# A change to a kernel

A Trainium2 kernel in raw Bass. Each change is traced through the code before it is run; then its result is given, and at the end why.

## The inputs

From the reference program:

~~~python
D_MODEL = 2048
BATCH = 1
SEQ = 256
DEPTH = 2
HEAD_DIM = 64
EPS = 1e-6
NEG = -1e30
A_WIDTH = D_MODEL // 2
A_BLOCKS = 16
A_BLOCK = A_WIDTH // A_BLOCKS
CONV_WIDTH = 4
RG_C = 8.0
B_HEADS = (D_MODEL // 2) // HEAD_DIM
B_WIDTH = B_HEADS * HEAD_DIM
DILATION_PAIRS = ((128, 1), (512, 4), (2048, 16))
EVEN_IN = 2 * A_WIDTH + 3 * B_WIDTH
EVEN_MIX = A_WIDTH + B_WIDTH
C_HEADS = D_MODEL // (2 * HEAD_DIM)
C_QK = HEAD_DIM
C_V = 2 * HEAD_DIM
ODD_IN = C_HEADS * (4 * C_QK + C_V)
ODD_MIX = C_HEADS * C_V
Q_BLOCK = 128
ROPE_THETA = 500000.0
ROT_DIM = HEAD_DIM // 4
D_FF = -(-8 * D_MODEL // (3 * 256)) * 256
N_EVEN = (DEPTH + 1) // 2
N_ODD = DEPTH // 2
kernel_name = "hybrid_rglru_dilated_diffattn_encoder"
~~~

The reference program's inputs, by name, type and shape:

~~~text
x: float32 [1, 256, 2048]
norm_mix_pre: float32 [2, 2048]
norm_mix_post: float32 [2, 2048]
norm_ffn_pre: float32 [2, 2048]
norm_ffn_post: float32 [2, 2048]
ev_w_in: float32 [1, 2048, 5120]
ev_conv_w: float32 [1, 4, 1024]
ev_conv_b: float32 [1, 1024]
ev_w_r: float32 [1, 2, 16, 64, 64]
ev_b_r: float32 [1, 2, 1024]
ev_w_i: float32 [1, 2, 16, 64, 64]
ev_b_i: float32 [1, 2, 1024]
ev_lam: float32 [1, 2, 1024]
ev_w_out: float32 [1, 2048, 2048]
od_w_in: float32 [1, 2048, 6144]
od_lam_q1: float32 [1, 64]
od_lam_k1: float32 [1, 64]
od_lam_q2: float32 [1, 64]
od_lam_k2: float32 [1, 64]
od_subln: float32 [1, 128]
od_w_out: float32 [1, 2048, 2048]
ffn_w_gate: float32 [2, 2048, 5632]
ffn_w_up: float32 [2, 2048, 5632]
ffn_w_down: float32 [2, 5632, 2048]
~~~

## The kernel

This version passes the check below. Parts that the changes do not touch are left out, as marked.

~~~python
import math
from contextlib import ExitStack
import numpy as np
import concourse.bass as bass
from concourse import mybir
F32 = mybir.dt.float32
F32R = mybir.dt.float32r
BF16 = mybir.dt.bfloat16
ALU = mybir.AluOpType
ACT = mybir.ActivationFunctionType
AX = mybir.AxisListType
P = 128
T = 256
NT = T // P
D = 2048
KC = 512
KT = KC // P
NC = D // KC
EPS = 1e-6
NEG = -1e30
HD = 64
SCALE = HD ** -0.5
# ... lines 23 to 28 left out
CV = 2 * HD
# ... lines 30 to 40 left out
RG_X = 6
# ... lines 42 to 47 left out
class Task:
    def __init__(self, kind, b=0, layer=None, slot=None, passes=(0, 3), src=None, what=None, g=0, t=0, c=0, i=0,
                 n=0, u=0, s=0, head=0, head_free=0, v_group=0, evac=None):
        self.kind, self.b, self.layer = kind, b, layer
# ... lines 52 to 55 left out
        self.head, self.head_free, self.v_group, self.evac = head, head_free, v_group, evac
# ... lines 57 to 61 left out
        self.u, self.n, self.first, self.last, self.layer = u, n, first, last, layer
# ... lines 63 to 67 left out
ENTRIES = ("P1B", "P1A", "d0", "P5A", "d1", "P5B", "P6A", "P6B", "P3B",
# ... lines 69 to 95 left out
        self.layer, self.j, self.index, self.first = layer, j, index, j == 0
# ... lines 97 to 109 left out
class Part:
    def __init__(self, layer=0, tasks=None, bodies=None, tail=None):
        self.layer, self.tasks, self.bodies, self.tail = layer, tasks, bodies, tail
# ... lines 113 to 116 left out
    return u + 1 + min(lead, 1 + max(u, 0) // 2)
class Plan:
    def __init__(self):
        self.u = self.n = self.e = self.m = self.heads = self.ropes = 0
        self.stats = self.squares = self.updates = self.xm = 0
        self.y_gains, self.y_counts = {"pool": 0, "dve": 0}, {}
        self.source = {}
        self.ready, self.read, self.pt, self.parts = {}, {}, {}, []
        self.stat, self.update, self.squared, self.y_gained = {}, {}, {}, {}
        self.bodies = 0
        self.place, self.after, self.heads_of, self.head_units, self.x_read, self.wholes, self.last_body = {}, {}, [], [], [], {}, []
        self.last_ups = []
    def slot(self, w, kg, n, first, last, **where):
        self.u += 1
        return Slot(self.u - 1, kg, n, first, last, w, **where)
def mixer_slots(plan, layer):
    slots, evacs, b = [], {}, 2 * layer
    def unit(w, kg, cb, region, first, last):
        slots.append(plan.slot(w, kg, plan.n, first, last, cb=cb, region=region, layer=layer))
# ... lines 136 to 145 left out
        task = Task(layer=layer, b=b, **what)
# ... lines 147 to 152 left out
    for i, (what, g, cb) in enumerate(order):
# ... lines 154 to 159 left out
        head_free = plan.heads + HEADS_OF_GROUP * (g - 1) if g >= 2 else 0
# ... lines 161 to 168 left out
    for (what, g), evac in evacs.items():
        if what != "v":
            for t in range(NT):
                if (what, g) == ("xr", 0):
                    slots[evac.s + 1].mid.append(Task("T", b, layer, src=what, g=g, t=t, evac=evac))
                else:
                    put(evac.s + 1 + (what in ("q", "k")), kind="T", src=what, g=g, t=t, evac=evac)
    starts = [evacs["v", g].s + 1 + 2 * (layer == 0 and g == 0) for g in range(groups)]
    if layer == 1:
        starts[0] = evacs["k", 0].s + 3
    for s in range(len(slots)):
        for kind, lag in (("s0", 0), ("pt", 1), ("pv", 2), ("s", 0)):
            for g, start in enumerate(starts):
                i = s - start - lag
                if 0 <= i < HEADS_OF_GROUP:
                    task = put(s, kind=kind, g=g, i=i, n=plan.heads + HEADS_OF_GROUP * g + i, v_group=evacs["v", g].n)
                    if kind == "pt" and layer == 1:
                        slots[s].early.append(Task("difference", n=task.n))
    for g, start in enumerate(starts):
        kg = g + 2 if layer == 0 else g
        last_head = plan.heads + HEADS_OF_GROUP * (g + 1) - 1
        if layer == 1:
            put(start + HEADS_OF_GROUP + 1, kind="heads", g=g)
            slots[start + HEADS_OF_GROUP + 2].early.append(Task("heads_scale", g=g))
        for t in range(NT):
# ... lines 194 to 196 left out
            task = Task("T", b, layer, src="tok", g=kg, t=t, head=last_head)
            slots[s].post.insert(t if kg == 2 else len(slots[s].post), task)
    plan.heads += HEADS_OF_GROUP * groups
# ... lines 200 to 218 left out
        put(s, kind="zero_keys", i=i)
# ... lines 220 to 270 left out
        return next(i for i, task in enumerate(tasks) if task.kind == kind and task.u == u)
# ... lines 272 to 279 left out
def boundary(b, before, after):
    update, turn, square = boundary_tasks(b)
    add, y_square, rms_y, y_gain = y_tasks(b)
    s0, s1, s2, s3 = before
    a0, a1, a2, a3, a4, a5 = after
    u = s0.u
    tasks = half(s0, 0, [hi(u + 3)]) + half(s0, 1) + half(s1, 0, [lo(u + 2)], [hi(u + 4), add(s0, 1)])
    tasks += half(s1, 1, [], [lo(u + 3)]) + [add(s1, 0), y_square(s1, 0), hi(u + 5), add(s0, 0)] + half(s2, 0)
    tasks += [y_gain(1, 0, "dve"), lo(u + 4), add(s2, 0)] + half(s3, 0, [y_square(s0, 0)], [y_gain(0, 0, "dve")])
    tasks += [y_square(s2, 0), add(s3, 0), y_square(s3, 0), y_gain(2, 0), rms_y(0)] + half(s2, 1, [], [add(s1, 1)])
    tasks += [y_square(s0, 1), update(0, 0), add(s2, 1), hi(u + 6), lo(u + 5)]
    tasks += half(s3, 1, [turn(0, 0), y_square(s1, 1)])
    tasks += [add(s3, 1), update(1, 0), y_gain(0, 1, "dve"), y_gain(1, 1), y_square(s2, 1), y_square(s3, 1), rms_y(1), update(0, 1)]
# ... lines 293 to 303 left out
def last_boundary(b, before):
    update, turn, square = boundary_tasks(b)
    add, y_square, rms_y, y_gain = y_tasks(b)
    s0, s1, s2, s3 = before
    u = s0.u
    tasks = half(s0, 0) + [hi(u + 3), lo(u + 2)] + half(s1, 0) + [add(s0, 0), y_square(s0, 0), y_gain(0, 0)]
    tasks += half(s2, 0) + [add(s1, 0), y_square(s1, 0), y_gain(1, 0)] + half(s0, 1)
    tasks += [add(s2, 0), y_square(s2, 0), y_gain(2, 0), lo(u + 3), add(s0, 1), y_square(s0, 1), y_gain(0, 1)]
    tasks += half(s1, 1) + [add(s1, 1), y_square(s1, 1), y_gain(1, 1)] + half(s3, 0) + half(s2, 1)
    tasks += [add(s3, 0), y_square(s3, 0), rms_y(0), y_gain(3, 0, "dve"), add(s2, 1), y_square(s2, 1)]
    tasks += [update(0, 0), update(1, 0), Task("store", c=0, n=2, t=0), update(2, 0), update(3, 0), Task("store", c=2, n=2, t=0)]
    tasks += half(s3, 1) + [add(s3, 1), y_square(s3, 1), y_gain(2, 1, "dve"), rms_y(1), y_gain(3, 1, "dve")]
# ... lines 316 to 318 left out
def with_early_loads(tasks, body):
    ready = max(i for i, task in enumerate(tasks)
                if task.kind == "y_gain" and task.what == "pool" or task.kind == "T" and task.g == 1 and task.t == 1)
    early = [Task("early_load", src=body, what=name) for name in EARLY[:2]]
    return tasks[:ready + 1] + early + tasks[ready + 1:]
def number(plan, tasks):
    for task in tasks:
        if task.kind == "T":
            task.e = plan.e
            plan.e += 1
            if task.src != "x":
                plan.read["tok" if task.src == "tok" else "stage", task.t] = task.e
            key = {"x": ("x", task.b), "tok": ("y", task.layer)}.get(task.src, (task.src, task.layer))
            plan.ready[(*key, task.g, task.t)] = task.e
            plan.source[(*key, task.g, task.t)] = task
            if task.src == "tok":
                task.m = plan.m
                plan.m += 1
            if task.src == "x":
                task.m = plan.xm
                task.update = plan.update.get((task.b, task.g, task.t))
                plan.xm += KT
        elif task.kind == "pt":
            task.e = plan.e
            plan.e += 1
            plan.pt[task.n] = task.e
        elif task.kind in ("rms_x", "rms_y"):
            task.stat, task.sq = plan.stats, plan.squares
            plan.stat[task.kind, task.b, task.t] = plan.stats
            plan.stats += 1
        elif task.kind in ("square", "y_square"):
            task.sq, task.update = plan.squares, plan.update.get((task.b, task.c, task.t))
# ... lines 351 to 359 left out
        if task.kind in ("evac", "silu"):
# ... lines 361 to 367 left out
        if task.kind in ("evac", "update", "pv", "s", "silu", "gate_up"):
            task.tok_free = [plan.read.get(("tok", t)) for t in range(NT)]
            task.stage_free = [plan.read.get(("stage", t)) for t in range(NT)]
        if task.kind == "s":
            task.prev_pt = plan.pt.get(task.n - 1)
# ... lines 373 to 385 left out
def make_plan():
    plan, before = Plan(), None
    for layer in range(2):
        slots = mixer_slots(plan, layer)
        plan.heads_of.append(plan.heads)
        n_gate, n_up = plan.n, plan.n + 1
        head = [plan.slot(w, kg, n, kg == 0, kg == NC - 1, layer=layer)
                for kg in range(NC) for w, n in (("gate", n_gate), ("up", n_up))]
        for b, part in ((2 * layer, slots), (2 * layer + 1, head)):
            for slot in part:
                slot.b = b
        head[-2].post.append(Task("silu", 2 * layer + 1, n=n_gate, u=head[-2].u))
        head[-1].post.append(Task("gate_up", n=n_gate, u=head[-1].u))
        bodies = [Body(layer, j, plan.bodies + j, plan.u + len(ENTRIES) * j, 0, 0, n_gate)
                  for j in range(NF - 1)]
        for body, after in zip(bodies, bodies[1:]):
            body.next, after.prev = after, body
        plan.head_units.append([slot.u for slot in head])
        plan.last_ups.append(head[-1].u)
        plan.bodies += NF - 1
        plan.last_body.append(plan.bodies - 1)
# ... lines 407 to 416 left out
        plan.x_read.append((max(task.sq for task in tasks if task.kind == "square" and task.b == b) + 1,
                            max(task.e for task in turns) + 1))
        for task in turns:
            if task.g >= 2:
                plan.wholes[task.e] = len(plan.wholes) + 1
        plan.parts.append(Part(layer, tasks=tasks))
# ... lines 423 to 427 left out
        plan.parts.append(Part(layer, bodies=bodies, tail=Tail(plan.e, plan.m)))
# ... lines 429 to 433 left out
        before = [plan.slot("down", 0, plan.n - NC + cb, True, True, cb=cb, region="y", layer=layer) for cb in range(NC)]
# ... lines 435 to 439 left out
    plan.parts.append(Part(tasks=tasks))
# ... lines 441 to 450 left out
        plan.place[key] = Place(buf, count[buf], [wait[:2] for wait in free[buf]])
# ... lines 452 to 466 left out
        for task in part.tasks or ():
# ... lines 468 to 481 left out
def trunk(nc, x, norm_mix_pre, norm_mix_post, norm_ffn_pre, norm_ffn_post,
# ... lines 483 to 485 left out
    plan = make_plan()
# ... lines 487 to 490 left out
    with ExitStack() as ctx:
        def sb(name, shape, dt=F32):
            return ctx.enter_context(nc.sbuf_tensor(name, shape, dt))
        def sem(name):
            return ctx.enter_context(nc.semaphore(name))
# ... lines 496 to 500 left out
        h_hi = sb("h_hi", [P, D // P, T], F32R)
        h_lo = sb("h_lo", [P, D // P, T], F32R)
        y_hi = sb("y_hi", [P, 2 * KT, T], F32R)
        y_lo = sb("y_lo", [P, 2 * KT, T], F32R)
        tok = sb("tok", [P, NT, KC])
        stage = sb("stage", [P, NT, KC])
        with ExitStack() as attention:
            vb = [attention.enter_context(nc.sbuf_tensor(f"vb{i}", [P, NT, KC], F32)) for i in range(2)]
            kz = attention.enter_context(nc.sbuf_tensor("kz", [P, KT, 2, T], F32))
# ... lines 510 to 512 left out
        queries = sb("queries", [P, 2, KT, T])
        prob = sb("prob", [P, 2, T])
        probT = sb("probT", [P, 2, T])
        packed = probT[:, 0, 0:P]
        logc = sb("logc", [P, NT, T])
# ... lines 518 to 522 left out
        rot = sb("rot", [P, 2, KC // HD, ROT])
# ... lines 524 to 528 left out
        rgx = sb("rgx", [P, (RG_X - 2) * T])
# ... lines 530 to 534 left out
        left_hi = {"S1A": y_hi[:, KT:2 * KT, 0:P], "S2A": y_hi[:, KT:2 * KT, P:T], "S3B": h_hi[:, 0:KT, P:T], "S4B": h_hi[:, 2 * KT:3 * KT, P:T]}
        left_lo = {"S1A": y_lo[:, KT:2 * KT, 0:P], "S2A": y_lo[:, KT:2 * KT, P:T], "S3B": h_lo[:, 0:KT, P:T], "S4B": h_lo[:, 2 * KT:3 * KT, P:T]}
# ... lines 537 to 539 left out
        spare = [prob[:, :, :].rearrange("p a b -> p (a b)"), probT[:, :, :].rearrange("p a b -> p (a b)"), rgx[:, 0:KC], rgx[:, KC:2 * KC]]
# ... lines 541 to 545 left out
        rg_x = [gq[:, 1024 + T * i:1024 + T * (i + 1)] for i in range(2)]
        rg_x += [rgx[:, T * i:T * (i + 1)] for i in range(RG_X - 2)]
# ... lines 548 to 550 left out
        for flat_buf in (qT[1][:, :, :].rearrange("p k t -> p (k t)"), kz_flat[:, KT * T:2 * KT * T]):
# ... lines 552 to 555 left out
        geluT = flat[:, 0:AT * T].rearrange("p (i t) -> p i t", i=AT)
        ss_y, ss_x = small[:, 0:8].rearrange("p (t c) -> p t c", t=2), small[:, 8:16].rearrange("p (t c) -> p t c", t=2)
        var_y, var_x, rstd_y, rstd_x = small[:, 16:18], small[:, 18:20], small[:, 20:22], small[:, 22:24]
        mx, nmx = small[:, 24:26], small[:, 26:28]
        den = [small[:, 28 + 2 * i:30 + 2 * i] for i in range(2)]
        rden = small[:, 32:34]
        nlam, lam_e, lam_s = small[:, 34:35], small[:, 36:38], small[:, 38:40]
        sub_ss, sub_var, sub_r = small[:, 40:48], small[:, 48:56], small[:, 56:64]
        minus_half = small[:, 64:72]
# ... lines 565 to 572 stand in the diff
        xT_in = [None] + [sem(f"xT_in{c}") for c in range(1, NC)]
        x0_hi = sem("x0_hi")
        xT_hi = sem("xT_hi")
        xT_lo = sem("xT_lo")
        first_hi = sem("first_hi")
        first_lo = sem("first_lo")
        hi_done = sem("hi_done")
# ... lines 580 to 603 left out
        s_done = sem("s_done")
        max_part = sem("max_part")
        nmx_done = sem("nmx_done")
        s_free = sem("s_free")
        exp_done = sem("exp_done")
        att_part = sem("att_part")
        att_done = sem("att_done")
        pv_done = sem("pv_done")
# ... lines 612 to 617 left out
        o_done = sem("o_done")
# ... lines 619 to 678 left out
        def region_of(task):
            t = task.t
            if task.src == "x" or task.g >= 2:
                kt = KT * (task.g if task.src == "x" else task.g - 2)
# ... lines 683 to 688 left out
        def _(sp):
# ... lines 690 to 724 left out
            def load_parameters():
# ... lines 726 to 731 left out
                for i, src in enumerate((od_lam_q1, od_lam_k1, od_lam_q2, od_lam_k2)):
                    sp.dma_start(lqk[:, HD * i:HD * (i + 1)], src[0].partition_broadcast(P)).then_inc(par_in, 16)
                sp.dma_start(sub_gain[:, :], od_subln[0].partition_broadcast(P)).then_inc(par_in, 16)
                sp.dma_start(logc[:, :, :], log_count.rearrange("(t p) k -> p t k", p=P)).then_inc(par_in, 16)
# ... lines 736 to 752 left out
            def block_load(body, name):
                cols, rows = slice((body.j + 1) * KC, (body.j + 2) * KC), slice(body.j * KC, (body.j + 1) * KC)
# ... lines 755 to 760 left out
            def load_slot(slot):
                block = NF - 1 if slot.w == "down" else slot.kg
                rows = slice(block * KC, (block + 1) * KC)
# ... lines 764 to 814 left out
        def _(act):
            def tile_hi(kt):
                act.activation(h_hi[:, kt, :], xT[:, kt, :], ACT.Copy, scale=pre[:, 0, kt:kt + 1]).then_inc(xT_hi, 1)
# ... lines 818 to 842 left out
            def square(task):
# ... lines 844 to 855 left out
                act.activation(junk[:, :], src[:, task.t, c * KC:(c + 1) * KC], ACT.Square,
                               accum_out=sums[:, task.t, c:c + 1]).then_inc(sq_done, 1)
# ... lines 858 to 860 left out
            def evac(task):
                slot, n = task.n % 2, task.n
                for t in range(NT):
# ... lines 864 to 866 left out
                    if task.what == "v":
                        if task.head_free:
                            act.wait_ge(o_done, task.head_free)
# ... lines 870 to 875 left out
                    act.activation(dst, acc[slot][t][:, :], func, scale=rstd_x[:, t:t + 1]).then_inc(acc_free[slot][t], 1)
            def input_hi(task):
                act.wait_ge(tp_done, task.e + 1)
                dst = region_of(task)[0]
                for k in range(KT):
                    kt = KT * task.g + k
                    act.activation(dst[:, k, :], input_tile(task.e, k), ACT.Copy,
                                   scale=pre[:, task.b, kt:kt + 1]).then_inc(x_hi, 1)
                    if k % 2 and task.e in plan.wholes:
                        for j in (k - 1, k):
                            kt = KT * task.g + j
                            ins = act.activation(yacc[:, task.t, kt * P:(kt + 1) * P], input_tile(task.e, j), ACT.Copy,
                                                 scale=pre[:, task.b, kt:kt + 1])
                        ins.then_inc(whole_done, 1)
            def transposed(task):
# ... lines 891 to 893 left out
                if task.src == "tok":
# ... lines 895 to 902 left out
                else:
                    if task.evac.head_free:
                        act.wait_ge(o_done, task.evac.head_free)
# ... lines 906 to 912 left out
            def keys_transposed(task):
                t0, src = task.t * P, tp[task.e % 2]
                act.wait_ge(keys_zero, 2 * task.layer + min(task.g, 1) + 1)
                for m in range(2):
                    rows = slice(HD * m, HD * (m + 1))
                    ins = act.activation(keys[task.g % 2][rows, :, m, t0:t0 + P], src[rows, :, :], ACT.Copy)
                ins.then_inc(tp_free[task.e % 2], 1)
            def softmax(task):
                n = task.n
                act.wait_ge(nmx_done, n + 1)
# ... lines 923 to 936 stand in the diff
                n = task.n
                act.wait_ge(tp_done, task.e + 1)
                if n:
                    act.wait_ge(pv_done, n)
                flat_tp = tp[task.e % 2][:, :, :].rearrange("p a b -> p (a b)")
                flat_pt = probT[:, :, :].rearrange("p a b -> p (a b)")
                cols = 2 * T if task.layer == 0 else T
                act.activation(flat_pt[:, 0:cols], flat_tp[:, 0:cols], ACT.Copy).then_inc(tp_free[task.e % 2], 1)
            def values(task):
                if task.layer == 1:
                    hd, t = task.i // 2, task.i % 2
                    act.wait_ge(o_done, task.n + 1)
# ... lines 949 to 952 left out
                    act.activation(probT[:, 1, 0:CV], tok[:, t, hd * CV:(hd + 1) * CV], ACT.Square,
                                   accum_out=sub_ss[:, task.i:task.i + 1]).then_inc(sub_sq, 1)
            def parameters(i):
                if i == 0:
                    act.wait_ge(par_T, 1)
                    act.activation(par[:, :], sc[:, :, :].rearrange("p a b -> p (a b)")[:, 0:PAR], ACT.Copy).then_inc(par_sb, 1)
                elif i == 1:
                    act.wait_ge(prep_v, 1)
                    act.activation(poly[:, 0, :], poly[:, 1, :], ACT.Exp, scale=-1.0).then_inc(prep_a, 1)
                    act.wait_ge(prep_v, 4)
                    act.activation(lam_e, lam_s, ACT.Exp).then_inc(prep_a, 1)
            def gates(i):
# ... lines 965 to 970 left out
                for d in range(2):
                    col = AT * d + i
                    act.activation(r[:, d, :], sc[:, d, :], ACT.Tanh, scale=0.5, bias=par[:, C_BR + col:C_BR + col + 1]).then_inc(rg_act, 1)
                    act.activation(gate_i[:, d, :], pv[:, d, :], ACT.Tanh, scale=0.5, bias=par[:, C_BI + col:C_BI + col + 1]).then_inc(rg_act, 1)
                act.wait_ge(rg_act, RG_ACT * i + 4)
                for d in range(2):
                    col = AT * d + i
                    act.activation(a[:, d, :], r[:, d, :], ACT.Exp, scale=hc[:, 1, col:col + 1], bias=hc[:, 1, col:col + 1]).then_inc(rg_act, 1)
                    act.activation(tanh[:, d, :], r[:, d, :], ACT.Tanh, scale=hc[:, 0, col:col + 1], bias=hc[:, 0, col:col + 1]).then_inc(rg_act, 1)
# ... lines 980 to 986 left out
            def task_of(task):
                if task.kind == "T":
# ... lines 989 to 1018 left out
            def silu(n, u, free):
                for t in range(NT):
                    wait_product(act, u, t)
                    free(t)
                    act.activation(stage[:, t, :], acc[n % 2][t][:, :], ACT.Silu, scale=rstd_x[:, t:t + 1]).then_inc(acc_free[n % 2][t], 1)
# ... lines 1024 to 1026 left out
            def left_high(name, layer):
# ... lines 1028 to 1030 left out
                act.activation(left_hi[name], spare_of[name].rearrange("p (k c) -> p k c", k=KT), ACT.Copy,
                               scale=-1.0 if name[:2] == "S2" else 1.0).then_inc(left_hi_done, 1)
# ... lines 1033 to 1051 left out
            def silu_part(body, t):
# ... lines 1053 to 1057 left out
                act.activation(stage[:, t, :], corner if t else gate_low, ACT.Silu, scale=rstd_x[:, t:t + 1]).then_inc(silu_done[t], 1)
# ... lines 1059 to 1179 left out
        def _(pe):
# ... lines 1181 to 1184 left out
            def tile_unit(slot):
                u, n = slot.u, slot.n
                for k in range(KT):
                    for j, (a, w) in enumerate(((1, w_hi[u]), (1, w_lo[u]), (0, w_hi[u]))):
# ... lines 1189 to 1192 left out
                        kt = KT * slot.kg + k
                        if u % 2 == 0 and j == 0:
                            pe.wait_ge(*((xT_hi, kt) if kt else (x0_hi, 1)))
                        if u % 2 == 0 and j == 2:
                            pe.wait_ge(xT_lo, kt + 1)
                        for t in range(NT):
                            mm = pe.matmul(acc[n][t][:, :], operand(slot.lhs, a, k, t), w[:, k, :],
                                           start=slot.first and k == 0 and j == 0, stop=False)
                            if k == KT - 1 and j == 2:
                                mm.then_inc(unit_done if t else half_done, 1)
            def product(u, n, lhs, first, last, t, passes=(0, 3), high=None, low=None):
                hi_tile, lo_tile = w_hi[u % HI], w_lo[u % LO]
                for j in range(*passes):
# ... lines 1206 to 1216 left out
                    for k in range(KT):
                        mm = pe.matmul(acc[n % 2][t][:, :], operand(lhs, a, k, t), w[:, k, :],
                                       start=first and k == 0 and j == 0, stop=last and k == KT - 1 and j == 2)
                if passes[1] == 3:
                    mm.then_inc(unit_done if t else half_done, 1)
            def single(u, bank, a_hi, a_lo, start, stop, continues):
                hi_tile, lo_tile = w_hi[u % HI], w_lo[u % LO]
                pe.wait_ge(hi_done, u + 1)
                for j, (a, w) in enumerate(((a_hi, hi_tile), (a_hi, lo_tile), (a_lo, hi_tile))):
                    if j == 1:
                        pe.wait_ge(lo_done, u + 1)
                    for k in range(KT):
                        mm = pe.matmul(bank, a[:, k, :], w[:, k, :], start=start and k == 0 and j == 0, stop=stop and k == KT - 1 and j == 2,
                                       skip_group_check=continues)
                        if k == 0 and j == 0:
                            mm.then_inc(half_done, 1)
                mm.then_inc(unit_done, 1)
            def rows(kg, t):
                return [b[:, kg * KT:(kg + 1) * KT, t * P:(t + 1) * P] for b in (h_hi, h_lo)]
            def transposes(e, pieces):
                if e >= 2:
                    pe.wait_ge(tp_free[e % 2], e // 2)
                for dst, src in pieces:
                    ins = pe.transpose(dst, src, ident[:, :])
                ins.then_inc(tp_done, 1)
            def quarter(e, src, t):
                return [(tp[e % 2][:, k, :], src[:, t, k * P:(k + 1) * P]) for k in range(KT)]
            def task_of(task):
# ... lines 1245 to 1263 left out
                elif task.kind == "T":
# ... lines 1265 to 1269 left out
                    elif task.src == "tok":
                        if task.layer == 0:
                            pe.wait_ge(o_done, task.head + 1)
                        else:
                            pe.wait_ge(heads_done, task.g + 1)
                        src = tok
# ... lines 1276 to 1287 left out
                elif task.kind == "par" and task.i == 0:
                    pe.wait_ge(ident_in, 16)
                    pe.wait_ge(par_in, 16 * 12)
                    pe.transpose(sc[:, :, :].rearrange("p a b -> p (a b)")[:, 0:PAR], packed[0:PAR, :], ident[0:PAR, 0:PAR]).then_inc(par_T, 1)
                elif task.kind == "rg_gates":
# ... lines 1293 to 1299 left out
                    for j, bank in enumerate((sc, pv)):
                        for d in range(2):
                            mm = pe.matmul(bank[:, d, :], rg_w[i % 2][:, 2 * j + d, :], rg_x[i % RG_X], start=True, stop=True)
                    mm.then_inc(gates_done, 1)
                elif task.kind == "s0":
                    n = task.n
                    if n > 16:
                        pe.wait_ge(exp_done, n)
                    elif n:
                        pe.wait_ge(s_free, n)
                    else:
                        pe.wait_ge(rg_act, RG_ACT * (AT - 1) + 4)
                    if task.i == 0:
                        for src in "qk":
# ... lines 1314 to 1334 stand in the diff
                elif task.kind == "pv":
                    n = task.n
                    wait_event(pe, plan.pt[n])
                    if n:
                        pe.wait_ge(o_done, n)
                    if task.i == 0:
                        for t in range(NT):
# ... lines 1342 to 1351 stand in the diff
                            mm = pe.matmul(pv[:, 0, 0:CV], flat_pt[:, j * P:(j + 1) * P], v[:, j, hd * CV:(hd + 1) * CV],
                                           start=j == 0, stop=j == 1)
                    mm.then_inc(pv_done, 1)
            warm_up()
            for part in plan.parts:
                if part.tasks:
                    for task in part.tasks:
                        task_of(task)
                    continue
                def down_operand(e, t, ready):
                    pe.wait_ge(*ready)
                    transposes(e + t, quarter(e + t, tok, t))
                def quarter_product(body, name):
# ... lines 1365 to 1367 left out
                    if name[:2] == "P1":
# ... lines 1369 to 1372 left out
                        bank, a, start = corner, rows(first, 0), opens
                    elif name[:2] == "P2":
                        if opens:
                            pe.wait_ge(copied["P1"], body.index + 1)
                        bank, a, start = gate_low, rows(second, 0), False
# ... lines 1378 to 1385 left out
                    elif name[:2] == "P4":
                        if opens:
                            pe.wait_ge(copied["P7"], body.index + 1)
                        bank, a, start = corner, rows(second, 1), False
# ... lines 1390 to 1402 left out
                def down(body, j):
                    u = body.u[f"d{j}"]
                    hi_tile, lo_tile = w_hi[u % HI], w_lo[u % LO]
                    for t in range(NT):
# ... lines 1407 to 1415 left out
                        for i, (a, w) in enumerate(((y_hi, hi_tile), (y_hi, lo_tile), (y_lo, hi_tile))):
# ... lines 1417 to 1420 left out
                            for kt in range(KT):
                                mm = pe.matmul(down_banks[k], a[:, kt, t * P:(t + 1) * P], w[:, kt, :],
                                               start=body.first and i == 0 and kt == 0, stop=i == 2 and kt == KT - 1,
                                               skip_group_check=not body.first)
                        mm.then_inc(unit_done if t else half_done, 1)
# ... lines 1426 to 1478 left out
        def _(dve):
            def tile_lo(kt):
                dve.wait_ge(*((xT_hi, kt) if kt else (x0_hi, 1)))
# ... lines 1482 to 1503 left out
            def form(body, name):
# ... lines 1505 to 1512 left out
                dve.tensor_tensor(total, total, raw[place.buf][:, :, :], ALU.add).then_inc(form_done, 1)
# ... lines 1514 to 1516 left out
            def left_total(name, layer):
                pair, done = name[2], len(TOTALS) * layer + TOTALS.index(name)
                first, second = PAIRS[pair]
                def whole(dst, kg, t):
# ... lines 1521 to 1524 left out
                    dve.tensor_tensor(dst.rearrange("p (k c) -> p k c", k=KT), hi_ap.bitcast(F32), lo_ap.bitcast(F32),
                                      ALU.add).then_inc(left_part, 1)
# ... lines 1527 to 1543 left out
                if name[:2] == "S1":
                    ins = dve.tensor_tensor(s1, s1, s3, ALU.subtract)
                elif name[:2] == "S3":
                    ins = dve.tensor_tensor(s3, s2, s3, ALU.subtract)
                elif name[:2] == "S2":
                    ins = dve.tensor_tensor(s2, s1, s2, ALU.add)
                else:
                    ins = dve.tensor_tensor(s4, s2, s4, ALU.subtract)
                ins.then_inc(left_sum, 1)
# ... lines 1553 to 1559 left out
            def input_lo(task):
                hi_ap, lo_ap = region_of(task)
                for k in range(KT):
                    kt = KT * task.g + k
# ... lines 1564 to 1566 left out
                    ins = dve.scalar_tensor_tensor(lo_ap[:, k, :], input_tile(task.e, k), pre[:, task.b, kt:kt + 1],
                                                   hi_ap[:, k, :].bitcast(F32), ALU.mult, ALU.subtract)
                ins.then_inc(tp_free[task.e % 2], 1)
            def mean(task):
# ... lines 1571 to 1577 left out
                dve.tensor_reduce(var, sums, AX.X, ALU.add).then_inc(var_part, 1)
                dve.wait_ge(var_part, task.stat + 1)
                dve.tensor_scalar(var, var, 1.0 / D, EPS, ALU.mult, ALU.add).then_inc(var_done, 1)
            def update(task):
# ... lines 1582 to 1587 left out
                cols = slice(task.c * KC, (task.c + 1) * KC)
                r = xs[:, task.t, cols]
                dve.scalar_tensor_tensor(r, yacc[:, task.t, cols], rstd_y[:, task.t:task.t + 1], r,
                                         ALU.mult, ALU.add).then_inc(upd_done, 1)
            def y_gain(task):
                dve.wait_ge(sq_done, task.sq)
                dve.wait_ge(gain_in, 16 * task.b)
                cols = slice(task.c * KC, (task.c + 1) * KC)
                y = yacc[:, task.t, cols]
                dve.tensor_tensor(y, y, post_gain[:, cols], ALU.mult).then_inc(yg_dve, 1)
            def add_output(n, u, cb, start, t):
# ... lines 1599 to 1602 left out
                else:
                    dve.tensor_tensor(y, a, y, ALU.add).then_inc(acc_free[n % 2][t], 1)
            def softmax(task):
                n = task.n
                dve.wait_ge(s_done, n + 1)
                if n:
                    dve.wait_ge(exp_done, n)
# ... lines 1610 to 1622 stand in the diff
                n, k = task.n, 3 * (task.n - 16)
                dve.wait_ge(exp_done, n + 1)
                if k:
                    dve.wait_ge(att_done, n - 16)
                dve.reciprocal(rden, den[n % 2]).then_inc(att_part, 1)
                dve.wait_ge(att_part, k + 1)
                dve.tensor_tensor(rden[:, 1:2], rden[:, 1:2], nlam, ALU.mult).then_inc(att_part, 1)
                dve.tensor_scalar(prob[:, 0, :], prob[:, 0, :], rden[:, 0:1], None, ALU.mult).then_inc(att_part, 1)
                dve.wait_ge(att_part, k + 3)
                dve.scalar_tensor_tensor(prob[:, 0, :], prob[:, 1, :], rden[:, 1:2], prob[:, 0, :], ALU.mult, ALU.add).then_inc(att_done, 1)
            def values(task):
                n = task.n
                dve.wait_ge(pv_done, n + 1)
                for t in range(NT):
                    if task.i == 0 and task.tok_free[t] is not None:
                        dve.wait_ge(tp_done, task.tok_free[t] + 1)
                if task.layer == 0:
                    if n:
# ... lines 1641 to 1649 stand in the diff
                    dve.tensor_copy(tok[:, t, hd * CV:(hd + 1) * CV], pv[:, 0, 0:CV]).then_inc(o_done, 1)
            def heads_mean(g):
                dve.wait_ge(sub_sq, HEADS_OF_GROUP * (g + 1))
                if g:
                    dve.wait_ge(sub_rstd, g)
                dve.tensor_scalar(sub_var, sub_ss, 1.0 / CV, EPS, ALU.mult, ALU.add).then_inc(sub_var_done, 1)
            def heads_scale(g):
                dve.wait_ge(sub_rstd, g + 1)
                for i in range(HEADS_OF_GROUP):
                    o = tok[:, i % 2, i // 2 * CV:(i // 2 + 1) * CV]
                    ins = dve.scalar_tensor_tensor(o, o, sub_r[:, i:i + 1], sub_gain[:, :], ALU.mult, ALU.mult)
                ins.then_inc(heads_done, 1)
            def decay(i):
# ... lines 1663 to 1666 left out
                dve.scalar_tensor_tensor(t[:, :, :], r[:, :, :], 1.0, t[:, :, :], ALU.add, ALU.mult).then_inc(rg_decay, 1)
            def scan(i):
                k = RG_SCAN * i
                gate_i, a, t = [buf[i % 2] for buf in (rg_i, rg_a, rg_t)]
                for d in range(2):
                    dve.scalar_tensor_tensor(gate_i[:, d, :], gate_i[:, d, :], 1.0, rg_x[i % RG_X], ALU.add, ALU.mult).then_inc(rg_scan, 1)
# ... lines 1673 to 1678 left out
                dve.tensor_tensor_scan(rg_h[:, 0, :], a[:, 0, :], gate_i[:, 0, :], 0.0, ALU.mult, ALU.add).then_inc(rg_scan, 1)
                dve.tensor_tensor_scan(rg_h[:, 1, ::-1], a[:, 1, ::-1], gate_i[:, 1, ::-1], 0.0, ALU.mult, ALU.add).then_inc(rg_scan, 1)
            def recurrence_lo(i):
                r = rg_r[i % 2]
                dve.wait_ge(rg_scan, RG_SCAN * (i + 1))
                dve.tensor_tensor(r[:, 0, :], rg_h[:, 0, :], rg_h[:, 1, :], ALU.add).then_inc(rg_sum, 1)
# ... lines 1685 to 1688 left out
            def task_of(task):
                if task.kind == "T":
                    if task.src == "x":
                        input_lo(task)
                    elif task.src == "tok":
# ... lines 1694 to 1741 left out
            def prep(ins):
                ins.then_inc(prep_v, 1)
# ... lines 1744 to 1787 left out
            def upper_part(body, t):
                if t == 0:
                    dve.wait_ge(unit_done, body.last("P3") + 1)
                    dve.wait_ge(copied["P6"], body.index + 1)
                    dve.tensor_tensor(spare[1], upper, spare[1], ALU.add).then_inc(up_done[0], 1)
                else:
                    dve.wait_ge(copied["P5"], body.index + 1)
                    dve.wait_ge(copied["P7"], body.index + 1)
                    dve.tensor_tensor(spare[3], spare[2], spare[3], ALU.add).then_inc(up_done[1], 1)
# ... lines 1797 to 1886 left out
        def _(pool):
# ... lines 1888 to 1903 left out
            def rotate(task):
                for t in range(NT):
# ... lines 1906 to 1912 left out
                    heads = stage[:, t, :].rearrange("p (h e) -> p h e", e=HD)
# ... lines 1914 to 1917 left out
                    pool.tensor_tensor(rot[:, 0], heads[:, :, 0:ROT], per_head(0, ROT), ALU.mult).then_inc(rope_part, 1)
                    pool.tensor_tensor(rot[:, 1, :, 0:h2], heads[:, :, h2:ROT], per_head(ROT, ROT + h2), ALU.mult).then_inc(rope_part, 1)
                    pool.tensor_tensor(rot[:, 1, :, h2:ROT], heads[:, :, 0:h2], per_head(ROT + h2, 2 * ROT), ALU.mult).then_inc(rope_part, 1)
                    pool.wait_ge(rope_part, k + 3)
                    pool.tensor_tensor(heads[:, :, 0:ROT], rot[:, 0], rot[:, 1], ALU.add).then_inc(rope_done, 1)
            def convolve(i):
# ... lines 1924 to 1935 left out
                def tap(j, dst):
# ... lines 1937 to 1939 left out
                    pool.tensor_scalar(dst, xrT[:, i, j:j + T], *args).then_inc(conv_part, 1)
                tap(0, x_i)
                for j in range(1, CONV):
                    tap(j, tmp)
                    pool.wait_ge(conv_part, k + 2 * j)
                    pool.tensor_tensor(x_i, x_i, tmp, ALU.add).then_inc(conv_done if j == CONV - 1 else conv_part, 1)
# ... lines 1946 to 1972 left out
            pool.memset(xrT[:, :, CONV // 2 + T:XP], 0.0).then_inc(zero_done, 1)
            def transfer(body, name):
# ... lines 1975 to 1986 left out
                pool.dma_start(raw[total.buf][:, :, :], raw[part.buf][:, :, :], accum_op=ALU.add).then_inc(transferred[name], 16)
# ... lines 1988 to 2025 left out
~~~

## The check

Each version is built for the chip and then run in the instruction-level simulator with its race detector on. The run must end, and the outputs must be finite and agree with the reference within bounds. A version can fail by a data race, a semaphore race, a deadlock, NaN or inf, wrong values, a read of memory that it has not written, or a refusal by the build. The simulator fills memory that was never written with NaN and refuses most reads of bytes that still belong to an earlier tile.

## Change 1, to the kernel above

~~~diff
--- before.py
+++ after.py
@@ -565,8 +565,9 @@
         nrstd = [small[:, 72 + 2 * i:74 + 2 * i] for i in range(2)]
         acc = [[ctx.enter_context(nc.psum_tensor(f"acc{i}{t}", [P, KC], F32)) for t in range(NT)] for i in range(2)]
         tp = [ctx.enter_context(nc.psum_tensor(f"tp{i}", [P, KT, P], F32)) for i in range(2)]
-        sc = ctx.enter_context(nc.psum_tensor("sc", [P, 2, T], F32))
-        pv = ctx.enter_context(nc.psum_tensor("pv", [P, 2, T], F32))
+        heads = ctx.enter_context(nc.psum_tensor("heads", [P, 4, T], F32))
+        sc, pv = heads[:, 0:2, :], heads[:, 2:4, :]
+        scores = heads[:, 0::3, :]
         landed = [sem(f"landed{i}") for i in range(BLOCK_RAW)]
         first_landed = [[sem(f"first_landed{u}{k}") for k in range(KT - 1)] for u in range(TILE_UNITS)]
         x0_in = [sem(f"x0_in{k}") for k in range(KT)]
@@ -923,14 +924,14 @@
                 if n >= 2:
                     act.wait_ge(o_done, n - 1)
                 if task.layer == 0:
-                    for t in range(NT):
-                        ins = act.activation(prob[:, t, :], prob[:, t, :], ACT.Exp, scale=SCALE, bias=nmx[:, t:t + 1],
-                                             accum_out=den[n % 2][:, t:t + 1])
+                    for m in range(2):
+                        ins = act.activation(prob[:, m, :], prob[:, m, :], ACT.Exp, scale=SCALE, bias=nmx[:, m:m + 1],
+                                             accum_out=den[n % 2][:, m:m + 1])
                     ins.then_inc(exp_done, 1)
                 else:
                     act.wait_ge(tp_done, task.prev_pt + 1)
                     for m in range(2):
-                        ins = act.activation(prob[:, m, :], sc[:, m, :], ACT.Exp, scale=SCALE, bias=nmx[:, m:m + 1],
+                        ins = act.activation(prob[:, m, :], scores[:, m, :], ACT.Exp, scale=SCALE, bias=nmx[:, m:m + 1],
                                              accum_out=den[n % 2][:, m:m + 1])
                     ins.then_inc(exp_done, 1)
             def prob_transposed(task):
@@ -1314,21 +1315,18 @@
                             for t in range(NT):
                                 wait_event(pe, plan.ready[src, task.layer, task.g, t])
                     q, k, kt = qT[task.g % 2], keys[task.g % 2], task.i // 2
-                    if task.layer == 0:
-                        for t in range(NT):
-                            mm = pe.matmul(sc[:, t, :], q[:, kt, t * P:(t + 1) * P], k[:, kt, task.i % 2, :],
-                                           start=True, stop=True)
-                    else:
-                        t = task.i % 2
-                        mm = pe.matmul(sc[:, :, :].rearrange("p m t -> p (m t)"), q[:, kt, t * P:(t + 1) * P],
-                                       k[:, kt, :, :].rearrange("p m t -> p (m t)"), start=True, stop=True)
+                    t = task.i % 2
+                    for m in range(2):
+                        rows = slice(m * HD, (m + 1) * HD)
+                        mm = pe.matmul(scores[:, m, :], q[rows, kt, t * P:(t + 1) * P], k[rows, kt, m, :],
+                                       start=True, stop=True)
                     mm.then_inc(s_done, 1)
                 elif task.kind == "pt":
                     if task.layer == 0:
                         pe.wait_ge(exp_done, task.n + 1)
                         flat_tp = tp[task.e % 2][:, :, :].rearrange("p a b -> p (a b)")
-                        transposes(task.e, [(flat_tp[:, j * T + t * P:j * T + (t + 1) * P], prob[:, t, j * P:(j + 1) * P])
-                                            for j in range(2) for t in range(NT)])
+                        transposes(task.e, [(flat_tp[:, j * T + m * P:j * T + (m + 1) * P], prob[:, m, j * P:(j + 1) * P])
+                                            for j in range(2) for m in range(2)])
                     else:
                         pe.wait_ge(att_done, task.n - 16 + 1)
                         transposes(task.e, [(tp[task.e % 2][:, j, :], prob[:, 0, j * P:(j + 1) * P]) for j in range(2)])
@@ -1342,10 +1340,11 @@
                             wait_acc(pe, task.v_group, t)
                     v = vb[task.g % 2]
                     if task.layer == 0:
-                        for t in range(NT):
+                        for m in range(2):
+                            head = task.i // 2 * 2 + m
                             for j in range(2):
-                                mm = pe.matmul(pv[:, 0, t * HD:(t + 1) * HD], probT[:, j, t * P:(t + 1) * P],
-                                               v[:, j, task.i * HD:(task.i + 1) * HD], start=j == 0, stop=j == 1)
+                                mm = pe.matmul(pv[:, 0, m * HD:(m + 1) * HD], probT[:, j, m * P:(m + 1) * P],
+                                               v[:, j, head * HD:(head + 1) * HD], start=j == 0, stop=j == 1)
                     else:
                         flat_pt, hd = probT[:, 0, :], task.i // 2
                         for j in range(2):
@@ -1610,13 +1609,13 @@
                 if task.layer == 0:
                     if n:
                         dve.wait_ge(tp_done, task.prev_pt + 1)
-                    for t in range(NT):
-                        ins = dve.tensor_tensor_reduce(prob[:, t, :], sc[:, t, :], logc[:, t, :], 1.0, 3.0 * NEG,
-                                                       ALU.add, ALU.max, mx[:, t:t + 1])
+                    for m in range(2):
+                        ins = dve.tensor_tensor_reduce(prob[:, m, :], scores[:, m, :], logc[:, task.i % 2, :], 1.0, 3.0 * NEG,
+                                                       ALU.add, ALU.max, mx[:, m:m + 1])
                     ins.then_inc(s_free, 1)
                     dve.wait_ge(s_free, n + 1)
                 else:
-                    dve.tensor_reduce(mx, sc[:, :, :], AX.X, ALU.max).then_inc(max_part, 1)
+                    dve.tensor_reduce(mx, scores, AX.X, ALU.max).then_inc(max_part, 1)
                     dve.wait_ge(max_part, n - 16 + 1)
                 dve.tensor_scalar(nmx, mx, -SCALE, None, ALU.mult).then_inc(nmx_done, 1)
             def difference(task):
@@ -1641,9 +1640,11 @@
                         dve.wait_ge(o_done, n)
                     dve.reciprocal(rden, den[n % 2]).then_inc(rden_done, 1)
                     dve.wait_ge(rden_done, n + 1)
-                    for t in range(NT):
-                        ins = dve.tensor_scalar(tok[:, t, task.i * HD:(task.i + 1) * HD], pv[:, 0, t * HD:(t + 1) * HD],
-                                                rden[:, t:t + 1], None, ALU.mult)
+                    t = task.i % 2
+                    for m in range(2):
+                        head = task.i // 2 * 2 + m
+                        ins = dve.tensor_scalar(tok[:, t, head * HD:(head + 1) * HD], pv[:, 0, m * HD:(m + 1) * HD],
+                                                rden[:, m:m + 1], None, ALU.mult)
                     ins.then_inc(o_done, 1)
                 else:
                     hd, t = task.i // 2, task.i % 2
~~~

### Trace

**Step 1. The diff by hunk.**
- PSUM: `sc` and `pv` (one 2 KiB bank each) become views of `heads` [P,4,256] fp32, 4 KiB. `scores = heads[:, 0::3, :]` takes rows 0 and 3.
- ACT softmax: layer 0 loops m; layer 1 reads `scores`.
- PE s0: two 64-row matmuls into `scores[:, m, :]`, for both layers.
- PE pt: index renamed t to m, same ranges.
- PE pv, layer 0: head becomes `task.i // 2 * 2 + m`.
- DVE softmax: reads `scores`, and `logc[:, task.i % 2, :]`.
- DVE values, layer 0: writes `tok[:, t, head...]` for two heads, one t.

**Step 2. PSUM space and views.** acc holds four banks, tp two, heads two: 16 KiB, as before. Everything allocated earlier is whole banks, so `heads` covers bytes 12288 to 16383. Rows 0 and 1 (sc) lie in bank 6, rows 2 and 3 (pv) in bank 7. `0::3` over four rows gives 0 and 3: scores 0 in bank 6, scores 1 in the upper half of bank 7. Each matmul output is 1 KiB and crosses no bank. `rg_gates` still finds `bank[:, d, :]` in views of the same shape.

**Step 3. Are the operands legal, and does the contraction still hold?** q[rows] and k[rows, kt, m] both start at partition 0 or 64, with K=64, M=128, N=256. `keys_transposed` writes exactly `keys[...][rows, :, m, ...]` for those rows, so every byte read is written, and the zero half is no longer read. The old full-K product added only zeros from the other half. The two matmuls occupy different row tiles and can overlap; the Trainium skill's PSUM page says different row tiles must not write one bank together. They write banks 6 and 7, so that hazard is absent. The TensorE page says matmuls finish in program order, so `mm.then_inc(s_done, 1)` on the second covers both. The local name `rows` hides the function `rows(kg, t)` inside `task_of`; its printed callers are in `quarter_product`, another scope. Lines 1245-1263 are left out.

**Step 4. Layer 0 indices.** Task i=0: kt 0, t 0, heads 0 and 1. i=3: kt 1, t 1, heads 2 and 3. i=7: kt 3, t 1, heads 6 and 7. Eight tasks cover 8 heads times 2 query tiles once each. `logc[:, t]` holds the query rows t against all 256 keys, which fits scores of tile t. The transposes put prob[m] keys j at column j*256+m*128; `probT[:, j, m*P:...]` reads that back against `v[:, j, head]`. Output columns m*64 go to `tok[:, t, head*64]`, scaled by `rden[:, m]` from `den` column m. The values agree, and `o_done` still rises by one per task.

**Step 5. Bank 7 is now shared: does pv(n-2) destroy scores(n)?** The slot order is s0(n), pt(n-1), pv(n-2), s(n). pv(n-2) issues `start=j == 0` on bank 7 after scores 1 of n was written there. On trn2 this clears bits, not data, over the bank. The score group is one matmul with start and stop, so nothing is left to accumulate. Likewise s0 cannot land inside a pv group, whose two matmuls are adjacent on the queue. Data survive.

**Step 6. Middle trip, layer 0, n=5: engine collisions on bank 7.** s0(5) waits `s_free >= 5`, the increment of DVE softmax(4). DVE order was values(2), softmax(4), and the DVE queue is FIFO; values(2)'s read of pv is over. PE then issues pv(3), and no DVE reader is outstanding. DVE values(3) waits `pv_done >= 4`; softmax(5) follows on the same queue, after pv(3) has finished. The next PE write into bank 7 is s0(6), waiting `s_free >= 6`, which is softmax(5). Every pair alternates.

**Step 7. First trips.** s0(0) waits `RG_ACT * (AT - 1) + 4`, which is after all four Tanh reads of sc and pv for the last gate. s0(1) waits s_free 1, s0(2) s_free 2, then pv(0), the first pv write. Ordered.

**Step 8. Last trips in a group.** Could pv(6) in the slot after s(7) write bank 7 while softmax(7) reads scores 1? s0 no longer supplies the wait. PE runs pt(7) before pv(6), and pt(7) waits `exp_done >= 8`; exp(7) waits `nmx_done` 8, issued after softmax(7)'s reads. In layer 1 the reader is also ACT exp; pt(n) waits `att_done`, whose difference waits `exp_done, n + 1`. That closes it for both layers.

**Step 9. Layer 1, middle trip n=20.** s0(20) waits `exp_done >= 20`: exp(19) has read both score banks, and it followed nmx of 19, hence values(17). exp(20) waits nmx 21, after values(18) on DVE, so ACT and DVE do not read bank 7 together. pv(19) follows s0(21), which waits exp(20).

**Step 10. Group changes.** s0 of a new group waits on s_free or exp_done of the previous head, and values of the last head may come later on DVE. If the next group starts 8 slots on, step 6 applies. With a wider gap, pv(7) waits `o_done >= 7`, leaving values(7) alone unordered by these lines. The token transposes make PE wait `o_done, task.head + 1`, or `heads_done`; for kg == 2 they are inserted at the front of `post`. If that slot is no later than the next s0, the read is closed. With a start gap of 9, values(6) would also be exposed. Start distances come from `order` and the slots of the token transposes from lines 194-196, which are left out. Products would also wait for weight work, but who does that work is not printed.

**Step 11. Layer switch.** s0(16) waits s_free 16. Values(15) read pv later, but PE has already executed the layer 0 tok transposes with `o_done >= 16`. Closed. After attention, exp reads of bank 7 precede values(last), so waits that guard values guard these too.

**Step 12. Weighing.** Values, shapes and operand rules hold. The riskiest new access is scores 1 in the pv bank. Its steady state is closed by `pe.wait_ge(s_free, n)` / `exp_done`, and its tail by the pt wait. The residual doubt is a bank conflict at a group change, resting on unprinted slot positions, where the front-inserted tok transposes point to an order. A pass is forecast, with B the likeliest failure.

Verdict before the run: it passes the check (chance of passing: 72 in 100).

### Result

The version failed with a data race.

~~~text
PsumBankConflict: PSUM bank conflict (core 0): PE WRITE(heads) and the earlier DVE READ(heads) both use PSUM bank 7, partitions 0-31, and nothing orders them: the earlier instruction is DVE instruction #865 and engine PE is only synchronized with DVE instructions through #863.
Prior Instruction I-20110 : DVE TensorCopy wait:S[pv_done]>=24 out=[dt.float32@tok_set+896:[[1024, 128], [1, 128]]] in=[dt.float32@heads_set+512:[[1024, 128], [1, 128]]]  update:S[o_done]++1
Current Instruction I-12366 :  PE Matmult out=[dt.float32@heads_set+768:[[1024, 128], [1, 256]]] in=[dt.float32@kz_set+131328:[[2048, 64], [1, 256]], dt.float32@queries_set+132096:[[2048, 64], [1, 128]]] start_tensor_calc=True stop_tensor_calc=True tile_size=(64, 128) tile_position=(64, 0)  update:S[s_done]++1
~~~

## Trying a fix

Step 10 found it. DVE #865 (`pv_done>=24`, `tok` +896) is values(23); the matmul to `heads` +768 is s0(24), ordered only through #863. A repair must make a group's first s0 wait for every product already issued; a fixed count of n could deadlock closely spaced groups.

~~~diff
--- before.py
+++ after.py
@@ -1180,4 +1180,5 @@
         @block.tensor
         def _(pe):
+            pv_issued = [0]
             def warm_up():
                 pe.wait_ge(zero_done, 2)
@@ -1305,4 +1306,6 @@
                 elif task.kind == "s0":
                     n = task.n
+                    if task.i == 0 and n:
+                        pe.wait_ge(o_done, pv_issued[0])
                     if n > 16:
                         pe.wait_ge(exp_done, n)
@@ -1333,4 +1336,5 @@
                 elif task.kind == "pv":
                     n = task.n
+                    pv_issued[0] = n + 1
                     wait_event(pe, plan.pt[n])
                     if n:
~~~

At s0(24), pv(23) has been issued, so the wait is `o_done >= 24` and covers the copy. Counting only products already on the PE queue keeps the wait satisfiable at any group spacing. Inside a group `s_free` or `exp_done` still orders the reads. No memory or semaphore is added. The remaining risk is a later user of bank 6 or 7 in left-out lines, or a value error not yet reached; a pass is likely. Chance of passing: 83 in 100.

The patched version passed the check.

The pass bears out the cause: with `pv_issued[0]` awaited at a group's first s0, the conflict is gone. This cures it by real order, though the patched version was not run on a chip. It gives up the overlap of that first score with the last issued product's copy, and it places the wait at every later group, where only one conflict was shown. The check found no other conflict.

## Why change 1 failed

The deciding rule is in the Trainium skill's PSUM page: a TensorE write and a VectorE read in one bank and quadrant must be ordered, even at disjoint columns. Before the change, `sc` and `pv` lay in separate banks, so a score needed no order after a copy of `pv`. On a chip an overlap raises `PSUM_COLLISION` and corrupts reads; how often the two would overlap was not measured.

The trace in hindsight. Step 10 found the exact hole, "leaving values(7) alone unordered by these lines", then leaned on token transposes inserted at the front of `post`. That rescue was not checked for layer 1. There `kg = g`, and `t if kg == 2 else len(slots[s].post)` appends group 0's transposes at the end. Their slot stands in left-out lines, so the `heads_done` wait gave no ground for an order before the next group's first s0. The message shows that no such wait came before s0(24), because it would have ordered PE after DVE #865.

The start distance itself rests on omitted lines. But `ODD_IN` is 6144, twelve 512-wide products of four slots each for four groups, which makes gaps beyond eight likely. An absent wait with a likely gap deserved more weight than a pass.

Step 10's "also" is wrong too: at a gap of nine s0(8) precedes pv(7), so values(6) is exposed instead of values(7). The count in the patched version follows the products issued, so it fits that gap as well. Step 8's pt wait protects the scores' readers, not the last values read. Step 12 names that doubt, but its "the front-inserted tok transposes point to an order" does not hold for group 0 of layer 1, whose transposes are appended.

To carry over. When two PSUM tensors are made to share a bank, list every access to each, reads included, and find the wait that orders any two by different engines in one quadrant, especially at the first head of a new group, where the steady-state chain of waits can run out.
